# First expert's down-projection weights loaded ahead into attention and mixer buffers, with expert scratch buffers relocated

A Trainium2 kernel in raw Bass, reviewed for correctness before it was run.

## The reference

~~~python
import math
import jax, jax.numpy as jnp
from jax import lax
import numpy as np
D_MODEL = 1024
BATCH = 1
SEQ = 128
DEPTH = 2
DEC_BATCH = 1
DEC_SEQ = 512
PAST_LEN = 128
GRID_W = 64
D_CONV = 512
CONV_WIDTH = 31
N_HEADS = 4
HEAD_DIM = 64
V_DIM = 2 * HEAD_DIM
D_QK = N_HEADS * 2 * HEAD_DIM
D_ATTN = N_HEADS * V_DIM
D_MIX = D_CONV + D_ATTN
D_IN = 2 * D_CONV + 2 * D_QK + D_ATTN
N_EXPERTS = 16
EC_FACTOR = 2
D_EXPERT = 1024
ROPE_BASE = 10000.0
ROPE_AXIS = HEAD_DIM // 2
EPS = 1e-6
Q_BLOCK = 128
kernel_name = "hymba_conformer_diffattn_ec_dit_step"
def rms_norm(x, g):
    x32 = x.astype(jnp.float32)
    y = x32 * lax.rsqrt(jnp.mean(x32 * x32, axis=-1, keepdims=True) + EPS)
    return y.astype(x.dtype) * g
def modulation(cvec, w_mod, b_mod):
    m = jax.nn.silu(cvec) @ w_mod + b_mod
    return jnp.split(m, 6, axis=-1)
def axial_rope_tables(T):
    rows = T // GRID_W
    row = jnp.repeat(jnp.arange(rows, dtype=jnp.float32), GRID_W)
    col = jnp.tile(jnp.arange(GRID_W, dtype=jnp.float32), rows)
    inv = ROPE_BASE ** (-jnp.arange(0, ROPE_AXIS, 2, dtype=jnp.float32) / ROPE_AXIS)
    ar = row[:, None] * inv
    ac = col[:, None] * inv
    shp = (1, T, 1, 1, ROPE_AXIS // 2)
    return (jnp.cos(ar).reshape(shp), jnp.sin(ar).reshape(shp),
            jnp.cos(ac).reshape(shp), jnp.sin(ac).reshape(shp))
def rotate_half_pairs(x, cos, sin):
    n = x.shape[-1] // 2
    x1, x2 = x[..., :n], x[..., n:]
    cos = cos.astype(x.dtype)
    sin = sin.astype(x.dtype)
    return jnp.concatenate([x1 * cos - x2 * sin, x2 * cos + x1 * sin], axis=-1)
def apply_axial_rope(x, rope):
    cos_r, sin_r, cos_c, sin_c = rope
    return jnp.concatenate([rotate_half_pairs(x[..., :ROPE_AXIS], cos_r, sin_r),
                            rotate_half_pairs(x[..., ROPE_AXIS:], cos_c, sin_c)], axis=-1)
def diff_attention(q, k, v, lam):
    B, S = q.shape[0], q.shape[1]
    nb = S // Q_BLOCK
    qb = q.reshape(B, nb, Q_BLOCK, N_HEADS, 2, HEAD_DIM).transpose(1, 0, 2, 3, 4, 5)
    scale = HEAD_DIM ** -0.5
    def one_block(qi):
        s = jnp.einsum('bqhcd,bkhcd->bchqk', qi, k).astype(jnp.float32) * scale
        p = jax.nn.softmax(s, axis=-1)
        a = p[:, 0] - lam * p[:, 1]
        return jnp.einsum('bhqk,bkhv->bqhv', a.astype(v.dtype), v)
    o = lax.map(one_block, qb)
    return o.transpose(1, 0, 2, 3, 4).reshape(B, S, N_HEADS, V_DIM)
def conv_module(a, g, conv_w, conv_b, ln_g, ln_b):
    u = a * jax.nn.sigmoid(g)
    u = lax.conv_general_dilated(
        u, conv_w[:, None, :].astype(u.dtype), window_strides=(1,),
        padding=[(CONV_WIDTH // 2, CONV_WIDTH // 2)],
        dimension_numbers=('NWC', 'WIO', 'NWC'), feature_group_count=D_CONV) + conv_b
    u32 = u.astype(jnp.float32)
    mu = jnp.mean(u32, axis=-1, keepdims=True)
    var = jnp.mean((u32 - mu) ** 2, axis=-1, keepdims=True)
    un = ((u32 - mu) * lax.rsqrt(var + EPS)).astype(u.dtype) * ln_g + ln_b
    return jax.nn.silu(un)
def expert_choice(h, w_router, w_gate, w_up, w_down):
    B, T, D = h.shape
    C = EC_FACTOR * T // N_EXPERTS
    aff = jax.nn.softmax(jnp.einsum('btd,de->bte', h, w_router).astype(jnp.float32), axis=-1)
    gsel, idx = lax.top_k(aff.transpose(0, 2, 1), C)
    xs = jax.vmap(lambda hb, ib: hb[ib])(h, idx)
    hid = jax.nn.silu(jnp.einsum('becd,edf->becf', xs, w_gate)) * jnp.einsum('becd,edf->becf', xs, w_up)
    ye = jnp.einsum('becf,efd->becd', hid, w_down) * gsel[..., None].astype(h.dtype)
    return jax.vmap(lambda yb, ib: jnp.zeros((T, D), yb.dtype).at[ib.reshape(-1)].add(yb.reshape(-1, D)))(ye, idx)
def trunk_layer(x, cvec, layer_idx, rope, ctx_k, ctx_v, norm1_g, w_mod, b_mod, w_in, conv_w, conv_b,
                conv_ln_g, conv_ln_b, lambda_q1, lambda_k1, lambda_q2, lambda_k2, subln_g, w_out,
                norm2_g, w_router, w_gate, w_up, w_down):
    B, T, _ = x.shape
    sh1, sc1, g1, sh2, sc2, g2 = modulation(cvec, w_mod, b_mod)
    h = rms_norm(x, norm1_g) * (1 + sc1) + sh1
    z = h @ w_in
    conv_a, conv_g, q, k, v = jnp.split(
        z, [D_CONV, 2 * D_CONV, 2 * D_CONV + D_QK, 2 * D_CONV + 2 * D_QK], axis=-1)
    q = q.reshape(B, T, N_HEADS, 2, HEAD_DIM)
    k = k.reshape(B, T, N_HEADS, 2, HEAD_DIM)
    v = v.reshape(B, T, N_HEADS, V_DIM)
    if rope is None:
        keys, vals = k, v
    else:
        q = apply_axial_rope(q, rope)
        keys = jnp.concatenate([apply_axial_rope(k, rope), ctx_k.astype(k.dtype)], axis=1)
        vals = jnp.concatenate([v, ctx_v.astype(v.dtype)], axis=1)
    lam_init = 0.8 - 0.6 * math.exp(-0.3 * layer_idx)
    lam = (jnp.exp(jnp.sum(lambda_q1.astype(jnp.float32) * lambda_k1.astype(jnp.float32)))
           - jnp.exp(jnp.sum(lambda_q2.astype(jnp.float32) * lambda_k2.astype(jnp.float32))) + lam_init)
    o = diff_attention(q, keys, vals, lam)
    o = rms_norm(o, subln_g) * (1.0 - lam_init)
    mix = jnp.concatenate([conv_module(conv_a, conv_g, conv_w, conv_b, conv_ln_g, conv_ln_b),
                           o.reshape(B, T, D_ATTN)], axis=-1)
    x = x + g1 * (mix @ w_out)
    h2 = rms_norm(x, norm2_g) * (1 + sc2) + sh2
    x = x + g2 * expert_choice(h2, w_router, w_gate, w_up, w_down)
    return x, k, v
def setup_inputs(seed: int = 0) -> dict:
    key = jax.random.key(seed)
    ks = jax.random.split(key, 32)
    def nrm(k, shape, scale):
        return jax.random.normal(k, shape, jnp.float32) * scale
    gain = lambda k, shape: 1.0 + nrm(k, shape, 0.01)
    return {
        "x_prompt": nrm(ks[0], (BATCH, SEQ, D_MODEL), 1.0),
        "x_sample": nrm(ks[1], (DEC_BATCH, DEC_SEQ, D_MODEL), 1.0),
        "c": nrm(ks[2], (DEC_BATCH, D_MODEL), 1.0),
        "cache_k": nrm(ks[3], (DEC_BATCH, DEPTH, PAST_LEN, N_HEADS, 2, HEAD_DIM), 1.0),
        "cache_v": nrm(ks[4], (DEC_BATCH, DEPTH, PAST_LEN, N_HEADS, V_DIM), 1.0),
        "c_ctx": nrm(ks[5], (D_MODEL,), 1.0),
        "norm1_g": gain(ks[6], (DEPTH, D_MODEL)),
        "w_mod": nrm(ks[7], (DEPTH, D_MODEL, 6 * D_MODEL), 0.5 * D_MODEL ** -0.5),
        "b_mod": nrm(ks[8], (DEPTH, 6 * D_MODEL), 0.02),
        "w_in": nrm(ks[9], (DEPTH, D_MODEL, D_IN), D_MODEL ** -0.5),
        "conv_w": nrm(ks[10], (DEPTH, CONV_WIDTH, D_CONV), CONV_WIDTH ** -0.5),
        "conv_b": nrm(ks[11], (DEPTH, D_CONV), 0.02),
        "conv_ln_g": gain(ks[12], (DEPTH, D_CONV)),
        "conv_ln_b": nrm(ks[13], (DEPTH, D_CONV), 0.02),
        "lambda_q1": nrm(ks[14], (DEPTH, HEAD_DIM), 0.1),
        "lambda_k1": nrm(ks[15], (DEPTH, HEAD_DIM), 0.1),
        "lambda_q2": nrm(ks[16], (DEPTH, HEAD_DIM), 0.1),
        "lambda_k2": nrm(ks[17], (DEPTH, HEAD_DIM), 0.1),
        "subln_g": gain(ks[18], (DEPTH, V_DIM)),
        "w_out": nrm(ks[19], (DEPTH, D_MIX, D_MODEL), D_MIX ** -0.5),
        "norm2_g": gain(ks[20], (DEPTH, D_MODEL)),
        "w_router": nrm(ks[21], (DEPTH, D_MODEL, N_EXPERTS), D_MODEL ** -0.5),
        "w_gate": nrm(ks[22], (DEPTH, N_EXPERTS, D_MODEL, D_EXPERT), D_MODEL ** -0.5),
        "w_up": nrm(ks[23], (DEPTH, N_EXPERTS, D_MODEL, D_EXPERT), D_MODEL ** -0.5),
        "w_down": nrm(ks[24], (DEPTH, N_EXPERTS, D_EXPERT, D_MODEL), D_EXPERT ** -0.5),
        "final_norm_g": gain(ks[25], (D_MODEL,)),
    }
def reference(x_prompt, x_sample, c, cache_k, cache_v, c_ctx, norm1_g, w_mod, b_mod, w_in, conv_w,
              conv_b, conv_ln_g, conv_ln_b, lambda_q1, lambda_k1, lambda_q2, lambda_k2, subln_g,
              w_out, norm2_g, w_router, w_gate, w_up, w_down, final_norm_g):
    rope = axial_rope_tables(x_sample.shape[1])
    c_ctx_vec = c_ctx[None, None, :]
    c_lat = c[:, None, :]
    xp, xs = x_prompt, x_sample
    new_k, new_v = [], []
    for l in range(DEPTH):
        w = (norm1_g[l], w_mod[l], b_mod[l], w_in[l], conv_w[l], conv_b[l], conv_ln_g[l], conv_ln_b[l],
             lambda_q1[l], lambda_k1[l], lambda_q2[l], lambda_k2[l], subln_g[l], w_out[l], norm2_g[l],
             w_router[l], w_gate[l], w_up[l], w_down[l])
        xp, kp, vp = trunk_layer(xp, c_ctx_vec, l, None, None, None, *w)
        new_k.append(kp)
        new_v.append(vp)
        xs, _, _ = trunk_layer(xs, c_lat, l, rope, cache_k[:, l], cache_v[:, l], *w)
    y_prompt = rms_norm(xp, final_norm_g)
    y_sample = rms_norm(xs, final_norm_g)
    new_cache_k = jnp.stack(new_k, axis=1)
    new_cache_v = jnp.stack(new_v, axis=1)
    return (y_prompt, y_sample, new_cache_k, new_cache_v)
_drawn_inputs = setup_inputs
def setup_inputs(seed=0):
    import zlib
    import numpy as np
    out = dict(_drawn_inputs(seed))
    spreads = {}
    factors = {'norm1_g': 5.74,
     'conv_b': 6.766,
     'conv_ln_g': 8.0,
     'conv_ln_b': 8.0,
     'lambda_k2': 2.717,
     'subln_g': 8.0,
     'norm2_g': 6.4,
     'final_norm_g': 5.554}
    for name, (base, spread) in spreads.items():
        noise = np.random.default_rng([zlib.crc32(name.encode()), seed]).standard_normal(out[name].shape)
        drawn = base * np.exp(spread * noise) if base else spread * noise
        out[name] = __import__('jax').numpy.asarray(drawn.astype(out[name].dtype))
    for name, factor in factors.items():
        out[name] = (out[name] * factor).astype(out[name].dtype)
    return out
~~~

## The kernel before

This version passed the check below.

Parts that the change does not touch are left out, as marked.

~~~python
import math
from contextlib import ExitStack
import numpy as np
import concourse.bass as bass
from concourse import mybir
D = 1024
DEPTH = 2
N_CTX, N_LAT, PAST = 128, 512, 128
N_TOK = N_CTX + N_LAT
H, HD = 4, 64
VD = 2 * HD
D_CONV, TAPS = 512, 31
GRID_W = 64
ROPE_BASE, ROPE_AXIS = 10000.0, HD // 2
EXPERTS, D_EXP = 16, 1024
CAP_CTX, CAP_LAT = 2 * N_CTX // EXPERTS, 2 * N_LAT // EXPERTS
CAP = CAP_LAT + CAP_CTX
EPS = 1e-6
P = 128
KD = D // P
TILES = N_TOK // P
CH = D_CONV // P
HALO = TAPS // 2
U_LEN = HALO + N_CTX + HALO + N_LAT + HALO
C_LEN = N_CTX + HALO + N_LAT
LAT0 = N_CTX + HALO
BANK = 512
UNIT = KD * BANK
SLOTS = 6
MAP_STEP = BANK + 3 * P
MOD_ORDER = (0, 1, 2, 3, 4, 5, 10, 11, 6, 7, 8, 9)
MOD_FIRST = 4
BLK = BANK // P
HALF = P // 2
STRIP = P // 4
PROJ_ORDER = (0, 1, 3, 2, 4)
BLOCKS = 4 * BLK + TILES
BLOCK_LIST = ((0, 0), (1, 0), (0, 1), (1, 1), (0, 2), (0, 3), (1, 2), (1, 3)) + tuple(
    (i, b) for i in (2, 3) for b in range(BLK))
PROJ_SLOTS = ((0, 1), (2, 3))
MOD_SLOTS = ((2, 3), (1, 0))
UNIT_SLOTS = ((2, 3, 4, 5, 1, 0), (1, 0, 4, 5, 3, 2))
OUT_SLOTS = ((1, 0), (3, 2))
MOD_LIST = ([(0, m) for m in MOD_ORDER] + [(1, m) for m in MOD_ORDER[:MOD_FIRST]],
            [(1, m) for m in MOD_ORDER[MOD_FIRST:]])
MOD_EARLY = (MOD_FIRST, 0)
MOD_BLOCK = 8
ATT = TILES * H
OUT_TILES = (1, 2, 3, 4, 0)
# ... lines 50 to 55 left out
def build(nc, x_prompt, x_sample, c, cache_k, cache_v, c_ctx, norm1_g, w_mod, b_mod, w_in, conv_w, conv_b,
          conv_ln_g, conv_ln_b, lambda_q1, lambda_k1, lambda_q2, lambda_k2, subln_g, w_out, norm2_g,
          w_router, w_gate, w_up, w_down, final_norm_g, rope_cos, rope_sin,
          y_prompt, y_sample, new_cache_k, new_cache_v):
    f32, u32 = mybir.dt.float32, mybir.dt.uint32
    ALU, ACT = mybir.AluOpType, mybir.ActivationFunctionType
    AX = mybir.AxisListType.X
    lam_init = [0.8 - 0.6 * math.exp(-0.3 * l) for l in range(DEPTH)]
    ctx = ExitStack()
    with ctx:
        def sb(name, shape, dt=f32):
            return ctx.enter_context(nc.sbuf_tensor(name, shape, dt))
        def signal(name, per_layer=0, unit=1):
            return Signal(ctx.enter_context(nc.semaphore(name)), per_layer, unit)
        x_res = nc.dram_tensor("x_res", (N_TOK, D), f32, kind="Internal").ap()
        x_unit = nc.dram_tensor("x_unit", (N_TOK, D), f32, kind="Internal").ap()
        ring = sb("weight_ring", [P, SLOTS, UNIT])
        free_slots = ring[:, SLOTS - 2:SLOTS, :].rearrange("p s n -> p (s n)")
        mix = sb("mix", [P, KD, N_TOK])
        u_gate = sb("u_gate", [P, CH * U_LEN])
        u = u_gate[:, :].rearrange("p (c n) -> p c n", c=CH)
        gate1 = u_gate[:, 0:2 * D].rearrange("p (v n) -> p v n", v=2)
        qk = sb("qk", [P, 2, H, N_TOK])
        q_t, k_t = qk[:, 0], qk[:, 1]
        qk_flat = qk[:, :, :, :].rearrange("p a h n -> p (a h n)")
        picked = qk_flat[0:CAP, 0:D]
        added = qk_flat[0:CAP, 2 * D:3 * D]
        v_sb = sb("v_sb", [P, TILES * BANK])
        v_tok = v_sb[:, :].rearrange("p (t n) -> p t n", t=TILES)
        h2_t = v_sb[:, 0:D].rearrange("p (k n) -> p k n", k=KD)
        picked_t = v_sb[:, D:D + KD * CAP].rearrange("p (k n) -> p k n", k=KD)
        x_all = qk_flat.rearrange("p (t n) -> p t n", t=TILES)
        mix_flat = mix[:, :, :].rearrange("p k n -> p (k n)")
        hid = mix_flat[:, 0:KD * CAP].rearrange("p (k n) -> p k n", k=KD)
        silu_g = mix_flat[:, KD * CAP:2 * KD * CAP].rearrange("p (b n) -> p b n", b=2)
        result_t = mix_flat[:, 2 * KD * CAP:3 * KD * CAP].rearrange("p (k n) -> p k n", k=KD)
        x_tile = sb("x_tile", [P, 2, D])
        x_norm = sb("x_norm", [P, D])
        conv_tmp = sb("conv_tmp", [P, 2, C_LEN])
        key_rows = x_tile[:, 1, 0:BANK]
        acc = free_slots[:, 0:CH * C_LEN].rearrange("p (c n) -> p c n", c=CH)
        o = CH * C_LEN
        rope_tmp = free_slots[:, o:o + H * N_LAT].rearrange("p (b n) -> p b n", b=H)
        prob = free_slots[:, o:o + 4 * N_TOK].rearrange("p (b c n) -> p b c n", b=2, c=2)
        a_row = free_slots[:, o + 4 * N_TOK:o + 6 * N_TOK].rearrange("p (b n) -> p b n", b=2)
        a_col = free_slots[:, o + 6 * N_TOK:o + 7 * N_TOK]
        conv_rstd = rope_tmp[:, 0:2, :].rearrange("p b n -> p (b n)")[:, 0:C_LEN]
        gate1_cols = free_slots[:, 0:2 * D].rearrange("p (v k n) -> p v k n", v=2, k=KD)
        gate2_cols = free_slots[:, o + 7 * N_TOK:o + 7 * N_TOK + KD * CAP].rearrange("p (k n) -> p k n", k=KD)
        assert o + 7 * N_TOK + KD * CAP <= 2 * UNIT and 2 * D <= o
        o_tok = sb("o_tok", [P, 2, H, VD])
        o_sq = conv_tmp[:, 1, 0:BANK].rearrange("p (h n) -> p h n", h=H)
        cos_sb = sb("cos_sb", [P, N_LAT])
        sin_sb = sb("sin_sb", [P, N_LAT])
        past_k_t = sb("past_k_t", [P, DEPTH, H, PAST])
        past_v = sb("past_v", [P, DEPTH, H * VD])
        gate2 = sb("gate2", [CAP, D])
        scale2_x = sb("scale2_x", [P, KD, CAP])
        shift2_x = sb("shift2_x", [P, KD, CAP])
        ident = sb("ident", [P, P])
        ones = sb("ones", [P, P])
        conv_cols = sb("conv_cols", [P, DEPTH, TAPS * CH])
        par_cols = sb("par_cols", [P, DEPTH, C_ALL])
        cond_rows = free_slots[0:2 * KD, 0:P]
        conv_rows = free_slots[0:TAPS * CH, P:P + DEPTH * P].rearrange("p (l n) -> p l n", l=DEPTH)
        par_rows = free_slots[0:C_ALL, 3 * P:3 * P + DEPTH * P].rearrange("p (l n) -> p l n", l=DEPTH)
        past_k = x_norm[:, 0:DEPTH * BANK].rearrange("p (l n) -> p l n", l=DEPTH)
        o_tok_flat = o_tok[:, :, :, :].rearrange("p b h n -> p (b h n)")
        lam_rows = o_tok_flat[:, 0:DEPTH * 4 * HD].rearrange("p (l f n) -> p l f n", l=DEPTH, f=4)
        lam_prod = o_tok_flat[:, DEPTH * 4 * HD:DEPTH * 6 * HD].rearrange("p (l f n) -> p l f n", l=DEPTH, f=2)
        cond_silu = sb("cond_silu", [P, KD, STRIP])
        mod_rows = x_tile[:, 0, 0:BANK]
        pair_sum = sb("pair_sum", [P, 2])
        lam_e = sb("lam_e", [P, DEPTH, 2])
# ... lines 130 to 149 left out
        aff = sb("aff", [P, EXPERTS])
        pick_space = qk_flat[0:EXPERTS, 4 * D:4 * D + N_TOK + 3 * CAP]
        aff_t = pick_space[:, 0:N_TOK]
        top_v = pick_space[:, N_TOK:N_TOK + CAP]
# ... lines 154 to 157 left out
        ps = ctx.enter_context(nc.psum_tensor("ps", [P, 8, BANK], f32))
        consts_ready = signal("consts_ready")
        cond_loaded = signal("cond_loaded", unit=16)
        rows_loaded = signal("rows_loaded", unit=16)
        misc_loaded = signal("misc_loaded", unit=16)
        setup_transposed = signal("setup_transposed")
        setup_copied = signal("setup_copied")
        cond_ready = signal("cond_ready")
        lam_summed = signal("lam_summed")
        lam_exped = signal("lam_exped")
        lam_ready = signal("lam_ready")
        par_ready = signal("par_ready")
        past_transposed = signal("past_transposed")
        past_copied = signal("past_copied")
        proj_loaded = [signal(f"proj_loaded{b}", 3 - b, 16) for b in range(2)]
        mod_loaded = [signal(f"mod_loaded{s}", unit=16) for s in range(4)]
        out_loaded = [signal(f"out_loaded{b}", 1, 16) for b in range(2)]
        expert_loaded = [signal(f"expert_loaded{i}", EXPERTS, 16) for i in range(6)]
        expert_used = signal("expert_used", 6 * EXPERTS)
        mod_rows_done = signal("mod_rows_done", len(MOD_LIST[0]))
        mod_rows_copied = signal("mod_rows_copied", len(MOD_LIST[0]))
        mod_cols_done = signal("mod_cols_done", len(MOD_LIST[0]))
        mod1_ready = signal("mod1_ready", 1)
        mod2_ready = signal("mod2_ready", 1)
        tile_loaded = [signal(f"tile_loaded{t}", 1, 16) for t in range(TILES)]
        x_loaded = [signal(f"x_loaded{b}", 3 - b, 16) for b in range(2)]
        ssq_ready = signal("ssq_ready", 1)
        mean_sq_ready = signal("mean_sq_ready", 1)
        rstd_ready = signal("rstd_ready", 1)
        x_norm_ready = signal("x_norm_ready", TILES)
        x_transposed = signal("x_transposed", TILES)
        h_lo_ready = signal("h_lo_ready", TILES)
        h_hi_ready = signal("h_hi_ready", TILES)
        halo_zero = signal("halo_zero", 1)
        proj_done = signal("proj_done", BLOCKS)
# ... lines 193 to 222 left out
        o_mixed = signal("o_mixed", TILES)
        out_done = signal("out_done", TILES)
        out_lo_used = signal("out_lo_used", 1)
        x2_ready = signal("x2_ready", TILES)
        ssq2_ready = signal("ssq2_ready", TILES)
        mean_sq2_ready = signal("mean_sq2_ready", TILES)
        rstd2_ready = signal("rstd2_ready", TILES)
        residual_written = [signal("residual_written0", 3 + EXPERTS, 16), signal("residual_written1", 2, 16)]
        unit_row_ready = signal("unit_row_ready", TILES)
        unit_stored = signal("unit_stored", TILES, 16)
# ... lines 233 to 285 left out
        def _(sp):
            def rows8(w):
                return w.rearrange("(k p) n -> p k n", p=P)
            def proj_unit(l, i):
                sp.dma_start(ring[:, PROJ_SLOTS[l][i % 2], :].rearrange("p (k n) -> p k n", k=KD),
                             rows8(w_in[l])[:, :, PROJ_ORDER[i] * BANK:(PROJ_ORDER[i] + 1) * BANK])\
                  .then_inc(proj_loaded[i % 2].sem, 16)
            def mod_unit(l, u):
                layer, m = MOD_LIST[l][u]
                sp.dma_start(ring[:, mod_slot(l, u), :].rearrange("p (k n) -> p k n", k=KD),
                             rows8(w_mod[layer])[:, :, m * BANK:(m + 1) * BANK])\
                  .then_inc(mod_loaded[mod_slot(l, u)].sem, 16)
            def out_unit(l, half):
                sp.dma_start(ring[:, OUT_SLOTS[l][half], :].rearrange("p (k n) -> p k n", k=KD // 2),
                             rows8(w_out[l])[:, half * 4:half * 4 + 4, :]).then_inc(out_loaded[half].sem, 16)
            def expert_src(l, e, i):
                w, half = (w_gate, w_up)[i % 2] if i < 4 else w_down, i // 2 if i < 4 else i - 4
                return w[l, e].rearrange("(k p) n -> p k n", p=P)[:, half * 4:half * 4 + 4, :]
            def expert_unit(l, e, i):
                sp.dma_start(ring[:, UNIT_SLOTS[l][i], :].rearrange("p (k n) -> p k n", k=KD // 2), expert_src(l, e, i))\
                  .then_inc(expert_loaded[i].sem, 16)
            sp.dma_start(cond_rows[0:KD, :], c_ctx.rearrange("(k p) -> k p", p=P)).then_inc(cond_loaded.sem, 16)
            sp.dma_start(cond_rows[KD:2 * KD, :], c[0].rearrange("(k p) -> k p", p=P)).then_inc(cond_loaded.sem, 16)
            for l in range(DEPTH):
                first, units = MOD_EARLY[l], len(MOD_LIST[l])
                for u in range(first):
                    mod_unit(l, u)
                for i in range(2):
                    if l == 0:
                        sp.wait_ge(*mod_rows_done.at(l, i + 1))
                    else:
                        sp.wait_ge(*expert_used.at(l - 1, 6 * (EXPERTS - 1) + i + 1))
                    proj_unit(l, i)
                for u in range(first, first + 2):
                    if l == 0:
                        sp.wait_ge(*mod_rows_done.at(l, u - 1))
                    else:
                        sp.wait_ge(*expert_used.at(l - 1, 6 * (EXPERTS - 1) + 5 + u))
                    mod_unit(l, u)
                for i in range(2, 4):
                    sp.wait_ge(*proj_done.at(l, block_no(i - 2, BLK - 1) + 1))
                    proj_unit(l, i)
                for n in range(MOD_BLOCK, BLOCKS):
                    u = mod_at(l, n)
                    if u is not None and u + 2 < units:
                        sp.wait_ge(*mod_rows_done.at(l, u + 1))
                        mod_unit(l, u + 2)
                    if n == 3 * BLK - 1:
                        sp.wait_ge(*proj_done.at(l, n + 1))
                        proj_unit(l, 4)
                    if n == 4 * BLK - 1:
                        sp.wait_ge(*proj_done.at(l, n + 1))
                        out_unit(l, 0)
                sp.wait_ge(*proj_done.at(l, BLOCKS))
                out_unit(l, 1)
                for i in range(6):
                    if i < 2:
                        sp.wait_ge(*mod_rows_done.at(l, units - 1 + i))
                    elif i == 2:
                        sp.wait_ge(*pv_done.at(l, ATT))
                        sp.wait_ge(*gates_transposed.at(l, 2))
                    elif i == 4:
                        sp.wait_ge(*out_lo_used.at(l, 1))
                    elif i == 5:
                        sp.wait_ge(*out_done.at(l, TILES))
                    expert_unit(l, 0, i)
                with sp.Fori(1, EXPERTS) as e:
                    for i in range(6):
                        sp.wait_ge(*expert_used.at(l, e * 6 + (i - 5)))
                        expert_unit(l, e, i)
        @block.tensor
        def _(pe):
            pe.wait_ge(*consts_ready.at(0, 2))
            pe.wait_ge(*cond_loaded.at(0, 2))
            nc.tensor.transpose(ps[:, 0, 0:2 * KD], cond_rows, ident[0:2 * KD, 0:2 * KD])\
              .then_inc(setup_transposed.sem, 1)
            pe.wait_ge(*rows_loaded.at(0, 8))
            for l in range(DEPTH):
                nc.tensor.transpose(ps[:, 7, l * TAPS * CH:(l + 1) * TAPS * CH], conv_rows[:, l, :],
                                    ident[0:TAPS * CH, 0:TAPS * CH])
                o = DEPTH * TAPS * CH + l * C_ALL
                last = nc.tensor.transpose(ps[:, 7, o:o + C_ALL], par_rows[:, l, :], ident[0:C_ALL, 0:C_ALL])
# ... lines 368 to 375 left out
            def modulation_rows(l, u):
                pe.wait_ge(mod_loaded[mod_slot(l, u)].sem, 16 * mod_loads(l, u))
                if l + u > 0:
                    pe.wait_ge(*mod_rows_copied.at(l, u))
                w = ring[:, mod_slot(l, u), :].rearrange("p (k n) -> p k n", k=KD)
                for k in range(KD):
                    c = k % 4
# ... lines 383 to 385 left out
            def modulation_cols(l, u):
                pe.wait_ge(*mod_rows_copied.at(l, u + 1))
                for b in range(BLK):
                    col = 2 * (u * BLK + b)
                    last = nc.tensor.matmul(ps[:, 7, col:col + 2], mod_rows[:, tokens(b)], pair_sum[:],
                                            start=True, stop=True)
                last.then_inc(mod_cols_done.sem, 1)
            def block_modulation(l, n):
# ... lines 394 to 408 left out
            for l in range(DEPTH):
# ... lines 410 to 421 left out
                for n, (i, b) in enumerate(BLOCK_LIST):
                    if b == 0:
                        pe.wait_ge(*proj_loaded[i % 2].at(l, i // 2 + 1))
                    w = ring[:, PROJ_SLOTS[l][i % 2], :].rearrange("p (k n) -> p k n", k=KD)
                    if n >= 3:
                        pe.wait_ge(*proj_copied.at(l, n - 2))
# ... lines 428 to 443 left out
                def conv_squares():
                    for j in range(CH):
# ... lines 446 to 448 left out
                        for c0, c1, bank in ((LAT0, C_LEN, 5), (0, N_CTX, 3)):
                            last = nc.tensor.matmul(ps[:, bank, 0:c1 - c0], ones[:], conv_tmp[:, j % 2, c0:c1],
                                                    start=(j == 0), stop=(j == CH - 1))
                        last.then_inc(square_used.sem, 1)
# ... lines 453 to 455 left out
                pe.wait_ge(*proj_loaded[0].at(l, 3))
                w = ring[:, PROJ_SLOTS[l][0], :].rearrange("p (k n) -> p k n", k=KD)
                for t in range(TILES):
                    n = 4 * BLK + t
# ... lines 460 to 476 left out
                def scores(s):
# ... lines 478 to 483 left out
                    if t == 0:
                        for m in range(2):
                            last = nc.tensor.matmul(dst[:, m, :], q[m], k[m][:, 0:N_CTX], start=True, stop=True)
                    else:
                        past = [past_k_t[m * HD:(m + 1) * HD, l, h, :] for m in range(2)]
# ... lines 489 to 520 left out
                def o_transposes(t):
                    pe.wait_ge(*o_normed.at(l, t + 1))
                    for h in range(H):
                        last = nc.tensor.transpose(ps[:, 6, tokens(h)], o_tok[:, t % 2, h, :], ident[:])
                    last.then_inc(o_transposed.sem, 1)
                pe.wait_ge(*centred.at(l, CH))
# ... lines 527 to 546 left out
                def out_tile(i, k0, k1):
# ... lines 548 to 550 left out
                    for k in range(k0, k1):
                        if i == 0 and k % 4 == 0:
                            pe.wait_ge(*out_loaded[k // 4].at(l, 1))
                        w = ring[:, OUT_SLOTS[l][k // 4], :].rearrange("p (k n) -> p k n", k=KD // 2)
                        for n in range(2):
                            last = nc.tensor.matmul(ps[:, 2 * (i % 2) + n, :], mix[:, k, tokens(t)],
                                                    w[:, k % 4, n * BANK:(n + 1) * BANK],
                                                    start=(k == 0), stop=(k == KD - 1))
                        if i == TILES - 1 and k == 3:
                            last.then_inc(out_lo_used.sem, 1)
                    if k1 == KD:
                        last.then_inc(out_done.sem, 1)
                def x2_transposes(i):
                    pe.wait_ge(*unit_row_ready.at(l, i + 1))
# ... lines 565 to 615 left out
                pe.wait_ge(*result_taken.at(l, 1))
                def picked_transposes(e):
                    pe.wait_ge(*gathered.at(l, e + 1))
                    for k in range(KD):
                        last = nc.tensor.transpose(ps[:, 6 + k // 4, (k % 4) * CAP:(k % 4 + 1) * CAP],
                                                   picked[:, tokens(k)], ident[0:CAP, 0:CAP])
                    last.then_inc(picked_transposed.sem, 1)
                def gate_up(e):
                    pe.wait_ge(*picked_ready.at(l, e + 1))
                    for i in range(4):
                        pe.wait_ge(*expert_loaded[i].at(l, e + 1))
                        w = ring[:, UNIT_SLOTS[l][i], :].rearrange("p (k n) -> p k n", k=KD // 2)
                        for f in range(KD):
                            for kk in range(KD // 2):
                                k = (i // 2) * (KD // 2) + kk
                                for c in range(2):
                                    o = f * P + c * HALF
                                    last = nc.tensor.matmul(
                                        ps[c * HALF:(c + 1) * HALF, 2 * (i % 2) + f // BLK,
                                           f % BLK * CAP:(f % BLK + 1) * CAP],
                                        w[:, kk, o:o + HALF], picked_t[:, k, :],
                                        start=(k == 0 and f % BLK == 0), stop=(k == KD - 1 and f % BLK == BLK - 1))
                        last.then_inc(expert_used.sem, 1)
                def down(e):
                    for half in range(2):
                        pe.wait_ge(*expert_loaded[4 + half].at(l, e + 1))
                        pe.wait_ge(*hid_ready.at(l, 2 * e + half + 1))
                        w = ring[:, UNIT_SLOTS[l][4 + half], :].rearrange("p (k n) -> p k n", k=KD // 2)
                        for d in range(KD):
                            for kk in range(KD // 2):
                                k = half * (KD // 2) + kk
                                for c in range(2):
                                    o = d * P + c * HALF
                                    last = nc.tensor.matmul(
                                        ps[c * HALF:(c + 1) * HALF, 4 + d // BLK, d % BLK * CAP:(d % BLK + 1) * CAP],
                                        w[:, kk, o:o + HALF], hid[:, k, :],
                                        start=(k == 0 and d % BLK == 0), stop=(k == KD - 1 and d % BLK == BLK - 1))
                            if half == 1 and d == BLK - 1:
                                last.then_inc(result_lo_done.sem, 1)
                        last.then_inc(expert_used.sem, 1)
                def result_transposes(e):
                    pe.wait_ge(*picked_scaled.at(l, e + 2))
                    for k in range(KD):
                        if k % BLK == 0:
                            pe.wait_ge(*result_copied.at(l, 2 * e + k // BLK + 1))
                        last = nc.tensor.transpose(ps[0:CAP, 6 + k // BLK, tokens(k % BLK)], result_t[:, k, :], ident[:])
                    last.then_inc(result_back.sem, 1)
                picked_transposes(0)
                with nc.Fori(0, EXPERTS, engines=[mybir.EngineType.PE], hint_back_edge=True) as e:
                    gate_up(e)
                    pe.wait_ge(*result_taken.at(l, e + 1))
                    picked_transposes(e + 1)
                    down(e)
                    result_transposes(e)
        @block.scalar
        def _(act):
            for src, at in ((b_mod, C_BMOD), (norm1_g, C_N1), (norm2_g, C_N2), (conv_b, C_CB),
                            (conv_ln_g, C_LG), (conv_ln_b, C_LB), (subln_g, C_SUB)):
                n = src.shape[1] // P
                act.dma_start(par_rows[at:at + n, :, :], src.rearrange("l (k p) -> k l p", p=P))\
                   .then_inc(rows_loaded.sem, 16)
            act.dma_start(conv_rows, conv_w.rearrange("l t (k p) -> (t k) l p", p=P)).then_inc(rows_loaded.sem, 16)
            act.wait_ge(*consts_ready.at(0, 2))
            act.wait_ge(*setup_transposed.at(0, 1))
            nc.scalar.activation(cond_silu[:, :, 0:2].rearrange("p k v -> p v k"),
                                 ps[:, 0, 0:2 * KD].rearrange("p (v k) -> p v k", v=2), ACT.Silu)\
              .then_inc(cond_ready.sem, 1)
            def copy_mod_rows(l, u):
# ... lines 684 to 687 left out
            for l in range(DEPTH):
# ... lines 689 to 697 left out
                for t in range(TILES):
                    act.wait_ge(*tile_loaded[t].at(l, 1))
                    last = nc.scalar.activation(mix_flat[:, t * D:(t + 1) * D], x_all[:, t, :], ACT.Square,
                                               accum_out=ssq[:, t:t + 1])
                last.then_inc(ssq_ready.sem, 1)
# ... lines 703 to 709 left out
                for n, (i, b) in enumerate(BLOCK_LIST):
                    lat, con = ps[:, 2 * (n % 3), :], ps[:, 2 * (n % 3) + 1, 0:N_CTX]
                    act.wait_ge(*proj_done.at(l, n + 1))
                    if i == 0:
# ... lines 714 to 716 left out
                        last = nc.scalar.activation(u[:, b, HALO:HALO + N_CTX], con, ACT.Copy)
                    elif i == 1:
                        if b >= 2:
                            act.wait_ge(*glu_ready.at(l, b - 1))
                        nc.scalar.activation(conv_tmp[:, b % 2, LAT0:C_LEN], lat, ACT.Sigmoid)
                        last = nc.scalar.activation(conv_tmp[:, b % 2, 0:N_CTX], con, ACT.Sigmoid)
                    else:
                        dst, scale = (k_t, 1.0) if i == 2 else (q_t, HD ** -0.5)
# ... lines 725 to 729 left out
                def square_conv():
                    for j in range(CH):
# ... lines 732 to 734 left out
                        for c0, c1 in ((0, N_CTX), (LAT0, C_LEN)):
                            last = nc.scalar.activation(conv_tmp[:, j % 2, c0:c1], acc[:, j, c0:c1], ACT.Square)
                        last.then_inc(squared.sem, 1)
                def conv_std():
# ... lines 739 to 841 left out
                with act.Fori(0, EXPERTS) as e:
                    for half in range(2):
                        act.wait_ge(*expert_used.at(l, e * 6 + 3))
                        nc.scalar.activation(silu_g[:, half, :].rearrange("p (f n) -> p f n", f=BLK),
                                             halves(half), ACT.Silu)\
                          .then_inc(silu_ready.sem, 1)
                    for half in range(2):
                        if half == 0:
                            act.wait_ge(*result_lo_done.at(l, e + 1))
                        else:
                            act.wait_ge(*expert_used.at(l, e * 6 + 6))
                        nc.scalar.activation(result_t[:, half * BLK:(half + 1) * BLK, :], halves(4 + half), ACT.Copy)\
                          .then_inc(result_copied.sem, 1)
# ... lines 855 to 866 left out
        def _(dve):
# ... lines 868 to 902 left out
            for l in range(DEPTH):
                def take_mod(at, layer, units):
                    lo, n = units[0] * BLK, len(units) * BLK
                    bias = par_cols[:, layer, C_BMOD + lo:C_BMOD + lo + n].unsqueeze(2).to_broadcast([P, n, 2])
# ... lines 907 to 997 left out
                first, units = MOD_EARLY[l], len(MOD_LIST[l])
                dve.wait_ge(*mod_cols_done.at(l, units))
                take_mod(first, l, MOD_ORDER[4:6])
                take_mod(first + 2, l, MOD_ORDER[6:8])
# ... lines 1002 to 1069 left out
                def x2(i):
                    dve.wait_ge(*out_done.at(l, i + 1))
                    if i == 0:
                        dve.wait_ge(*gates_ready.at(l, 1))
# ... lines 1074 to 1158 left out
                def gated_hidden(e):
                    for half in range(2):
                        dve.wait_ge(*expert_used.at(l, e * 6 + 4))
                        dve.wait_ge(*silu_ready.at(l, e * 2 + half + 1))
                        nc.vector.tensor_tensor(hid[:, half * BLK:(half + 1) * BLK, :],
                                                silu_g[:, half, :].rearrange("p (f n) -> p f n", f=BLK),
                                                halves(2 + half), ALU.mult).then_inc(hid_ready.sem, 1)
                def gated_result(e):
                    dve.wait_ge(*result_back.at(l, e + 1))
                    dve.wait_ge(*residual_written[0].at(l, e + 3))
                    nc.vector.scalar_tensor_tensor(added, ps[0:CAP, 6:8, :].rearrange("p b n -> p (b n)"),
                                                   gsel[:, bass.ds(e, 1)], gate2[:], ALU.mult, ALU.mult)\
                      .then_inc(result_taken.sem, 1)
                modulate_picked(0)
                with dve.Fori(0, EXPERTS) as e:
                    gated_hidden(e)
                    modulate_picked(e + 1)
# ... lines 1176 to 1186 left out
        def _(pool):
# ... lines 1188 to 1192 left out
            def own(n):
                pool.wait_ge(pool_step.sem, n)
            def inv_sqrt(dst, src, ready):
                nc.gpsimd.tensor_tensor(dst, src, neg_half[:, 0:src.shape[1]], ALU.pow).then_inc(ready.sem, 1)
# ... lines 1197 to 1202 left out
            nc.gpsimd.memset(ones[:], 1.0).then_inc(consts_ready.sem, 1)
            def load_x(dst, l, t, loaded):
                src = input_rows(t) if l == 0 else x_res[tokens(t), :]
                pool.dma_start(dst, src).then_inc(loaded.sem, 16)
            def load_misc():
                for l in range(DEPTH):
                    for f, src in enumerate((lambda_q1, lambda_k1, lambda_q2, lambda_k2)):
                        pool.dma_start(lam_rows[:, l, f, :], src[l:l + 1, :].to_broadcast([P, HD]))\
                            .then_inc(misc_loaded.sem, 16)
                    pool.dma_start(past_k[:, l, :], cache_k[0, l].rearrange("t h c d -> t (h c d)"))\
                        .then_inc(misc_loaded.sem, 16)
                    pool.dma_start(past_v[:, l, :], cache_v[0, l].rearrange("t h d -> t (h d)"))\
                        .then_inc(misc_loaded.sem, 16)
                    pool.dma_start(router[:, l], w_router[l].rearrange("(k p) e -> p k e", p=P))\
                        .then_inc(misc_loaded.sem, 16)
                pool.dma_start(cos_sb[:], rope_cos).then_inc(misc_loaded.sem, 16)
                pool.dma_start(sin_sb[:], rope_sin).then_inc(misc_loaded.sem, 16)
            for l in range(DEPTH):
                for t in range(TILES):
                    load_x(x_all[:, t, :], l, t, tile_loaded[t])
                pool.wait_ge(*mean_sq_ready.at(l, 1))
                inv_sqrt(rstd[:, 0:TILES], mean_sq[:, 0:TILES], rstd_ready)
                for at in (0, HALO + N_CTX, U_LEN - HALO):
                    last = nc.gpsimd.memset(u[:, :, at:at + HALO], 0.0)
                last.then_inc(halo_zero.sem, 1)
                if l == 0:
                    load_misc()
                pool.wait_ge(*mod_cols_done.at(l, len(MOD_LIST[l])))
                load_x(x_tile[:, 0, :], l, OUT_TILES[0], x_loaded[0])
                pool.wait_ge(*cache_stored.at(l, 2))
                load_x(x_tile[:, 1, :], l, OUT_TILES[1], x_loaded[1])
                def o_inv_sqrt(t):
                    pool.wait_ge(*o_mean_sq_ready.at(l, t + 1))
                    inv_sqrt(o_rstd[:, t % 2, :], o_ss[:, t % 2, :], o_rstd_ready)
                for t in range(TILES):
                    o_inv_sqrt(t)
                for i in range(TILES):
                    b = i % 2
                    pool.wait_ge(*x2_ready.at(l, i + 1))
                    pool.dma_start(x_res[tokens(OUT_TILES[i]), :], x_tile[:, b, :])\
                        .then_inc(residual_written[b].sem, 16)
                    pool.wait_ge(*mean_sq2_ready.at(l, i + 1))
                    inv_sqrt(rstd[:, TILES:TILES + 1], mean_sq[:, TILES:TILES + 1], rstd2_ready)
                    if i + 2 < TILES:
                        pool.wait_ge(*residual_written[b].at(l, i // 2 + 1))
                        pool.wait_ge(*unit_row_ready.at(l, i + 1))
                        load_x(x_tile[:, b, :], l, OUT_TILES[i + 2], x_loaded[b])
                def gather(e):
                    if e > 0:
                        pool.wait_ge(*picked_transposed.at(l, e))
                    at = e % EXPERTS
                    nc.gpsimd.indirect_dma_start(
                        out=picked, out_offset=None, in_=x_unit,
                        in_offset=bass.IndirectOffsetOnAxis(ap=row_idx[:, at:at + 1], axis=0))\
                      .then_inc(gathered.sem, 16)
                pool.wait_ge(*result_taken.at(l, 1))
                pool.wait_ge(*unit_stored.at(l, TILES))
                gather(0)
                if l == DEPTH - 1:
                    pool.dma_start(h2_t.rearrange("p k n -> p (k n)"),
                                   final_norm_g.rearrange("(a n) -> a n", a=1).to_broadcast([P, D]))\
                        .then_inc(gain_loaded.sem, 16)
                gather(1)
                pool.wait_ge(*residual_written[1].at(l, 2))
                for e in range(EXPERTS):
                    pool.wait_ge(*residual_written[0].at(l, 3 + e))
                    pool.wait_ge(*result_taken.at(l, e + 2))
                    nc.gpsimd.indirect_dma_start(
                        out=x_res, out_offset=bass.IndirectOffsetOnAxis(ap=row_idx[:, e:e + 1], axis=0),
                        in_=added, in_offset=None, compute_op=ALU.add)\
                      .then_inc(residual_written[0].sem, 16)
                    if e + 2 <= EXPERTS:
                        gather(e + 2)
                pool.wait_ge(*residual_written[0].at(l, 3 + EXPERTS))
            for t in range(TILES):
                load_x(x_all[:, t, :], DEPTH, t, tile_loaded[t])
            pool.wait_ge(*mean_sq_ready.at(DEPTH, 1))
            inv_sqrt(rstd[:, 0:TILES], mean_sq[:, 0:TILES], rstd_ready)
_INS = ['x_prompt', 'x_sample', 'c', 'cache_k', 'cache_v', 'c_ctx', 'norm1_g', 'w_mod', 'b_mod', 'w_in', 'conv_w',
        'conv_b', 'conv_ln_g', 'conv_ln_b', 'lambda_q1', 'lambda_k1', 'lambda_q2', 'lambda_k2', 'subln_g', 'w_out',
        'norm2_g', 'w_router', 'w_gate', 'w_up', 'w_down', 'final_norm_g']
_OUTS = [((1, N_CTX, D), 'float32'), ((1, N_LAT, D), 'float32'), ((1, DEPTH, N_CTX, H, 2, HD), 'float32'),
# ... lines 1285 to 1293 left out
def kernel(**inputs):
    import numpy as _np
    import concourse.bacc as _bacc
    from concourse import mybir as _mybir
    from concourse.bass_utils import run_bass_kernel_spmd as _run
    nc = _bacc.Bacc("TRN2", target_bir_lowering=False, num_devices=1)
    given = {name: _np.ascontiguousarray(inputs[name]) for name in _INS}
    given["rope_cos"], given["rope_sin"] = rope_constants()
    arrays, args = {}, []
    for name, a in given.items():
        arrays[f"in_{name}_dram"] = a
        args.append(nc.dram_tensor(f"in_{name}_dram", a.shape, _mybir.dt.from_np(a.dtype), kind="ExternalInput").ap())
    for i, (shape, dtype) in enumerate(_OUTS):
        dt = _mybir.dt.from_np(_np.dtype(dtype))
        args.append(nc.dram_tensor(f"out_{i}_dram", shape, dt, kind="ExternalOutput").ap())
# ... lines 1309 to 1312 left out
~~~

## The change

The change lets weight streaming run further ahead at the start of the expert phase. The first expert's two down-projection units go into the spare query/key and mixer storage (`extra_slots`), so the two ring slots they used can take the second expert's down units early. The gather, scatter, SiLU and result buffers move to `x_tile`, `conv_tmp` and `o_tok` to clear that storage. The first trip of the tensor engine's expert loop is peeled, and the load counts are adjusted to match.

~~~diff
--- before.py
+++ after.py
@@ -77,20 +77,18 @@
         gate1 = u_gate[:, 0:2 * D].rearrange("p (v n) -> p v n", v=2)
         qk = sb("qk", [P, 2, H, N_TOK])
         q_t, k_t = qk[:, 0], qk[:, 1]
         qk_flat = qk[:, :, :, :].rearrange("p a h n -> p (a h n)")
-        picked = qk_flat[0:CAP, 0:D]
-        added = qk_flat[0:CAP, 2 * D:3 * D]
         v_sb = sb("v_sb", [P, TILES * BANK])
         v_tok = v_sb[:, :].rearrange("p (t n) -> p t n", t=TILES)
         h2_t = v_sb[:, 0:D].rearrange("p (k n) -> p k n", k=KD)
         picked_t = v_sb[:, D:D + KD * CAP].rearrange("p (k n) -> p k n", k=KD)
         x_all = qk_flat.rearrange("p (t n) -> p t n", t=TILES)
         mix_flat = mix[:, :, :].rearrange("p k n -> p (k n)")
         hid = mix_flat[:, 0:KD * CAP].rearrange("p (k n) -> p k n", k=KD)
-        silu_g = mix_flat[:, KD * CAP:2 * KD * CAP].rearrange("p (b n) -> p b n", b=2)
-        result_t = mix_flat[:, 2 * KD * CAP:3 * KD * CAP].rearrange("p (k n) -> p k n", k=KD)
+        extra_slots = [qk_flat[:, 0:UNIT], mix_flat[:, D:D + UNIT]]
         x_tile = sb("x_tile", [P, 2, D])
+        picked, added = x_tile[0:CAP, 0, :], x_tile[0:CAP, 1, :]
         x_norm = sb("x_norm", [P, D])
         conv_tmp = sb("conv_tmp", [P, 2, C_LEN])
         key_rows = x_tile[:, 1, 0:BANK]
         acc = free_slots[:, 0:CH * C_LEN].rearrange("p (c n) -> p c n", c=CH)
@@ -103,8 +101,10 @@
         gate1_cols = free_slots[:, 0:2 * D].rearrange("p (v k n) -> p v k n", v=2, k=KD)
         gate2_cols = free_slots[:, o + 7 * N_TOK:o + 7 * N_TOK + KD * CAP].rearrange("p (k n) -> p k n", k=KD)
         assert o + 7 * N_TOK + KD * CAP <= 2 * UNIT and 2 * D <= o
         o_tok = sb("o_tok", [P, 2, H, VD])
+        silu_g = conv_tmp[:, :, :].rearrange("p b n -> p (b n)")[:, 0:KD * CAP].rearrange("p (b n) -> p b n", b=2)
+        result_t = o_tok[:, :, :, :].rearrange("p b h n -> p (b h n)")[:, 0:KD * CAP].rearrange("p (k n) -> p k n", k=KD)
         o_sq = conv_tmp[:, 1, 0:BANK].rearrange("p (h n) -> p h n", h=H)
         cos_sb = sb("cos_sb", [P, N_LAT])
         sin_sb = sb("sin_sb", [P, N_LAT])
         past_k_t = sb("past_k_t", [P, DEPTH, H, PAST])
@@ -171,10 +171,11 @@
         past_copied = signal("past_copied")
         proj_loaded = [signal(f"proj_loaded{b}", 3 - b, 16) for b in range(2)]
         mod_loaded = [signal(f"mod_loaded{s}", unit=16) for s in range(4)]
         out_loaded = [signal(f"out_loaded{b}", 1, 16) for b in range(2)]
-        expert_loaded = [signal(f"expert_loaded{i}", EXPERTS, 16) for i in range(6)]
+        expert_loaded = [signal(f"expert_loaded{i}", EXPERTS - i // 4, 16) for i in range(6)]
         expert_used = signal("expert_used", 6 * EXPERTS)
+        first_down_loaded = [signal(f"first_down_loaded{h}", 1, 16) for h in range(2)]
         mod_rows_done = signal("mod_rows_done", len(MOD_LIST[0]))
         mod_rows_copied = signal("mod_rows_copied", len(MOD_LIST[0]))
         mod_cols_done = signal("mod_cols_done", len(MOD_LIST[0]))
         mod1_ready = signal("mod1_ready", 1)
@@ -303,8 +304,11 @@
                 return w[l, e].rearrange("(k p) n -> p k n", p=P)[:, half * 4:half * 4 + 4, :]
             def expert_unit(l, e, i):
                 sp.dma_start(ring[:, UNIT_SLOTS[l][i], :].rearrange("p (k n) -> p k n", k=KD // 2), expert_src(l, e, i))\
                   .then_inc(expert_loaded[i].sem, 16)
+            def first_down_unit(l, half):
+                sp.dma_start(extra_slots[half].rearrange("p (k n) -> p k n", k=KD // 2), expert_src(l, 0, 4 + half))\
+                  .then_inc(first_down_loaded[half].sem, 16)
             sp.dma_start(cond_rows[0:KD, :], c_ctx.rearrange("(k p) -> k p", p=P)).then_inc(cond_loaded.sem, 16)
             sp.dma_start(cond_rows[KD:2 * KD, :], c[0].rearrange("(k p) -> k p", p=P)).then_inc(cond_loaded.sem, 16)
             for l in range(DEPTH):
                 first, units = MOD_EARLY[l], len(MOD_LIST[l])
@@ -337,20 +341,25 @@
                         sp.wait_ge(*proj_done.at(l, n + 1))
                         out_unit(l, 0)
                 sp.wait_ge(*proj_done.at(l, BLOCKS))
                 out_unit(l, 1)
-                for i in range(6):
+                for i in range(4):
                     if i < 2:
                         sp.wait_ge(*mod_rows_done.at(l, units - 1 + i))
                     elif i == 2:
                         sp.wait_ge(*pv_done.at(l, ATT))
                         sp.wait_ge(*gates_transposed.at(l, 2))
-                    elif i == 4:
-                        sp.wait_ge(*out_lo_used.at(l, 1))
-                    elif i == 5:
-                        sp.wait_ge(*out_done.at(l, TILES))
                     expert_unit(l, 0, i)
-                with sp.Fori(1, EXPERTS) as e:
+                first_down_unit(l, 0)
+                sp.wait_ge(*out_lo_used.at(l, 1))
+                expert_unit(l, 1, 4)
+                sp.wait_ge(*out_done.at(l, TILES))
+                first_down_unit(l, 1)
+                expert_unit(l, 1, 5)
+                for i in range(4):
+                    sp.wait_ge(*expert_used.at(l, i + 1))
+                    expert_unit(l, 1, i)
+                with sp.Fori(2, EXPERTS) as e:
                     for i in range(6):
                         sp.wait_ge(*expert_used.at(l, e * 6 + (i - 5)))
                         expert_unit(l, e, i)
         @block.tensor
@@ -635,13 +644,13 @@
                                            f % BLK * CAP:(f % BLK + 1) * CAP],
                                         w[:, kk, o:o + HALF], picked_t[:, k, :],
                                         start=(k == 0 and f % BLK == 0), stop=(k == KD - 1 and f % BLK == BLK - 1))
                         last.then_inc(expert_used.sem, 1)
-                def down(e):
+                def down(e, loaded, units):
                     for half in range(2):
-                        pe.wait_ge(*expert_loaded[4 + half].at(l, e + 1))
+                        pe.wait_ge(*loaded[half])
                         pe.wait_ge(*hid_ready.at(l, 2 * e + half + 1))
-                        w = ring[:, UNIT_SLOTS[l][4 + half], :].rearrange("p (k n) -> p k n", k=KD // 2)
+                        w = units[half].rearrange("p (k n) -> p k n", k=KD // 2)
                         for d in range(KD):
                             for kk in range(KD // 2):
                                 k = half * (KD // 2) + kk
                                 for c in range(2):
@@ -660,13 +669,18 @@
                             pe.wait_ge(*result_copied.at(l, 2 * e + k // BLK + 1))
                         last = nc.tensor.transpose(ps[0:CAP, 6 + k // BLK, tokens(k % BLK)], result_t[:, k, :], ident[:])
                     last.then_inc(result_back.sem, 1)
                 picked_transposes(0)
-                with nc.Fori(0, EXPERTS, engines=[mybir.EngineType.PE], hint_back_edge=True) as e:
+                gate_up(0)
+                picked_transposes(1)
+                down(0, [first_down_loaded[half].at(l, 1) for half in range(2)], extra_slots)
+                result_transposes(0)
+                with nc.Fori(1, EXPERTS, engines=[mybir.EngineType.PE], hint_back_edge=True) as e:
                     gate_up(e)
                     pe.wait_ge(*result_taken.at(l, e + 1))
                     picked_transposes(e + 1)
-                    down(e)
+                    down(e, [expert_loaded[4 + half].at(l, e) for half in range(2)],
+                         [ring[:, UNIT_SLOTS[l][4 + half], :] for half in range(2)])
                     result_transposes(e)
         @block.scalar
         def _(act):
             for src, at in ((b_mod, C_BMOD), (norm1_g, C_N1), (norm2_g, C_N2), (conv_b, C_CB),
@@ -1256,15 +1270,16 @@
                         in_offset=bass.IndirectOffsetOnAxis(ap=row_idx[:, at:at + 1], axis=0))\
                       .then_inc(gathered.sem, 16)
                 pool.wait_ge(*result_taken.at(l, 1))
                 pool.wait_ge(*unit_stored.at(l, TILES))
+                pool.wait_ge(*residual_written[0].at(l, 3))
+                pool.wait_ge(*residual_written[1].at(l, 2))
                 gather(0)
                 if l == DEPTH - 1:
                     pool.dma_start(h2_t.rearrange("p k n -> p (k n)"),
                                    final_norm_g.rearrange("(a n) -> a n", a=1).to_broadcast([P, D]))\
                         .then_inc(gain_loaded.sem, 16)
                 gather(1)
-                pool.wait_ge(*residual_written[1].at(l, 2))
                 for e in range(EXPERTS):
                     pool.wait_ge(*residual_written[0].at(l, 3 + e))
                     pool.wait_ge(*result_taken.at(l, e + 2))
                     nc.gpsimd.indirect_dma_start(
~~~

## The check

The check is the build for the chip, then a run in the instruction-level simulator with its race detector on. The run must end, and the outputs must be finite and agree with the reference within bounds. The ways it can end:

A. it passes
B. a data race: two accesses to the same memory (SBUF, PSUM or DRAM) that nothing orders, a PSUM bank conflict among them
C. a semaphore race: a wait that different increments can meet, or an increment or clear that is not ordered with a wait and can change what the wait sees
D. deadlock or hang: instructions wait on each other for ever, whether the build finds the cycle, the simulator stops, or the run times out
E. NaN or inf turns up in an output or on the way
F. wrong values: finite, but they differ from the reference by more than the check allows
G. a read of memory that was never written or still holds another tile's data, or an access out of bounds
H. the build refuses the kernel: no space, an operand or instruction that the hardware rules do not allow, or a check of the builder such as low-precision accumulation
I. the chip stops the program with an error

## The review, before the run

**Layout.** `qk_flat` has 2·4·640 = 5120 columns. `extra_slots[0]` takes 0..4095, and `pick_space` starts at `4 * D` = 4096 and ends at 4976, so they do not meet. `mix_flat` also has 5120 columns: `hid` takes 0..639 and `extra_slots[1]` takes 1024..5119. `silu_g` needs 640 of the 1310 columns of `conv_tmp`, and `result_t` needs 640 of the 1024 of `o_tok`. The new views follow the tensors they view, their shapes match, and no SBUF is added.

**`extra_slots[0]`, written by SP DMA.** The write follows `pv_done.at(l, ATT)`. The scores that read `q_t` and `k_t` come earlier on the tensor engine than the last PV product. The key-cache transposes must also come earlier, because Pool waits for `cache_stored` before `o_inv_sqrt`, which the output transposes need. `down(0)` waits for `first_down_loaded`. The next writer is the next layer's `x_all` load, behind `residual_written[0].at(l, 3 + EXPERTS)` and so behind `down(0)`.

This is the place that deserves the least trust. An elided activation that used idle `qk` columns as scratch for the second norm's squares would race with this DMA. No visible view other than `q_t`, `k_t` and `x_all` remains on that range.

**`extra_slots[1]`.** The write follows `out_done.at(l, TILES)`, after the last matmul that reads `mix`. The next layer's squares into `mix_flat` wait for `tile_loaded`, far behind `down(0)`.

**`picked` in `x_tile[:, 0]`.** `gather(0)` now waits for `unit_stored`, `residual_written[0]` = 3 and `residual_written[1]` = 2. Tiles 0, 2, 4 and tiles 1, 3 give exactly those counts. The unit row is made from the residual tile, so `unit_stored` also covers the norm's reads. The extra `gather(16)` is consumed by `picked_transposes(16)` before `result_transposes(15)`. Next-layer `mod_rows` writes wait for later tensor-engine work.

**`added` in `x_tile[:, 1]`.** `gated_result(0)` names only `residual_written[0]`, but the other half is ordered too. Pool waits for `residual_written[1]` before `gather(0)`, whose completion leads through the transposes and expert work to `result_back`. The moved wait starts this chain. Later trips wait for `residual_written[0].at(l, e + 3)`, which covers the previous scatter. The final scatter finishes before the next layer loads, so `key_rows` is safe.

**`silu_g` and `result_t`.** Their earlier users finish before the expert phase. Reuse from trip to trip keeps the old chain: `hid_ready` precedes `down(e)`, and `result_transposes(e)` precedes `gate_up(e + 1)`.

**Counts.**
- `expert_loaded[0..3]` gets 16 loads per layer and `expert_loaded[4..5]` gets 15, matching `EXPERTS - i // 4`. The tensor engine waits with `at(l, e)` for e = 1..15; in layer 1 that is 16·(15 + e).
- `first_down_loaded` gets one load and one wait per layer.
- `expert_used` still rises by 6 + 15·6 = 96. Expert 1's units 0..3 wait for 1..4. Expert 2's units 4 and 5 wait for 11 and 12, expert 1's two down uses. The next layer's waits 91, 92, 95 and 96 stay right.
- No two loads on one `expert_loaded` semaphore are in flight together.

**Ring slots.** In layer 0, unit 4 uses slot 1 (output half 0) and unit 5 uses slot 0 (half 1). In layer 1 they use slots 3 and 2. `out_lo_used` and `out_done` guard the right ones.

**Progress and PSUM.** The peeled trip keeps the order gate/up, next transposes, down, result transposes. Its missing wait for `result_taken.at(l, 1)` is already made before `picked_transposes(0)`. SP issues every first-expert load before it waits for `expert_used`, so there is no cycle. Banks 6 and 7 are reused only after `picked_ready`, as before.

**Numerics.** `expert_src(l, 0, 4 + half)` selects the same weight rows, and start and stop flags are unchanged.

Chances: A 0.81, B 0.10, C 0.02, D 0.02, E 0.01, F 0.02, G 0.01, H 0.01, I 0.00.

Forecast: A

## The result

The version passed the check. It also gave the right result on a Trainium2 chip.

## An earlier try

An earlier version of this change failed with a data race:

~~~text
RaceCondition: Single-core race (core 0)
WRITE(x_tile) without proper synchronization with prior op READ(x_tile) that updates residual_written0 to 48, but this WRITE only waited on residual_written0 >= 32. Both are SDMA packets (numbered per (queue, engine) ring, over the whole run, in the order their producers registered them): prior is packets on SWDGE queue 0 (qPoolDynamic) engines 0,1,2,3,4,5,6,7,8,9,10,11,12,13,14,15 (#30 on engine 0); current is packets on SWDGE queue 0 (qPoolDynamic) engines 0,1,2,3,4,5,6,7,8,9,10,11,12,13,14,15 (#31 on engine 0): the two DMAs spray these bytes over their engines differently (or the simulator  [cut]
Prior Instruction I-6996 :  PL DMACopy wait:S[x2_ready]>=5 out=[dt.float32@x_res_set:[[1024, 128], [1, 1024]]] in=[dt.float32@x_tile_set:[[2048, 128], [1, 1024]]] queue=qPoolDynamic mode=Copy oob_is_err=True cce_op=AluOpType.bypass single_packet=False ant_dge_precooked=False  update:S[residual_written0]+=16
[cut]
~~~

From that version to this one:

~~~diff
--- before.py
+++ after.py
@@ -1265,25 +1265,26 @@
                     if e > 0:
                         pool.wait_ge(*picked_transposed.at(l, e))
                     at = e % EXPERTS
                     nc.gpsimd.indirect_dma_start(
                         out=picked, out_offset=None, in_=x_unit,
                         in_offset=bass.IndirectOffsetOnAxis(ap=row_idx[:, at:at + 1], axis=0))\
                       .then_inc(gathered.sem, 16)
                 pool.wait_ge(*result_taken.at(l, 1))
                 pool.wait_ge(*unit_stored.at(l, TILES))
+                pool.wait_ge(*residual_written[0].at(l, 3))
+                pool.wait_ge(*residual_written[1].at(l, 2))
                 gather(0)
                 if l == DEPTH - 1:
                     pool.dma_start(h2_t.rearrange("p k n -> p (k n)"),
                                    final_norm_g.rearrange("(a n) -> a n", a=1).to_broadcast([P, D]))\
                         .then_inc(gain_loaded.sem, 16)
                 gather(1)
-                pool.wait_ge(*residual_written[1].at(l, 2))
                 for e in range(EXPERTS):
                     pool.wait_ge(*residual_written[0].at(l, 3 + e))
                     pool.wait_ge(*result_taken.at(l, e + 2))
                     nc.gpsimd.indirect_dma_start(
                         out=x_res, out_offset=bass.IndirectOffsetOnAxis(ap=row_idx[:, e:e + 1], axis=0),
                         in_=added, in_offset=None, compute_op=ALU.add)\
                       .then_inc(residual_written[0].sem, 16)
                     if e + 2 <= EXPERTS:
                         gather(e + 2)
~~~

## Which parts matter

Each of these was run through the same check:

- the change without its part at lines 1260 to 1266 (from `gather(0)`) of the kernel before: failed with a data race ("RaceCondition: Single-core race (core 0) / WRITE(x_tile) without proper synchronization with prior op READ(x_tile) that updates residual_written0 to 48, but this WRITE only waited on residual_written0 >= 32. Both are SDMA packets (numbered per (queue, engine) ring, over the whole run, in the order their producers registered them): prior is packets on SWDGE queue 0 (qPoolDynamic) engines 0,1,2,3,4,5,6,7,8,9,10,11,12,13,14,15 (#30 on engine 0); current is packets on SWDGE queue 0 (qPoolDynamic) engines 0,1,2,3,4,5,6,7,8,9,10,11,12,13,14,15 (#31 on engine 0")

## Why

**`picked` over row 0 of `x_tile`.** The runs decide this place. The change puts `picked` in `x_tile[0:CAP, 0, :]`, the row from which Pool stores residual tiles. The store loop runs i = 0..4 with `b = i % 2`, so row 0 is stored at i = 0, 2 and 4, which brings `residual_written[0]` to 16, 32 and 48 in layer 0.

Inside that loop Pool waits for a store only under `if i + 2 < TILES:`. The last such wait on row 0 is at i = 2, for `at(l, 2)`, which is 32. The store at i = 4 is issued and not waited for, and the next Pool DMA in code order is `gather(0)`, which writes row 0.

The report of the earlier try says the same. The prior read waits for `x2_ready` >= 5 and updates `residual_written0` to 48, while the write "only waited on residual_written0 >= 32".

`unit_stored` does not replace the missing wait. It says that the unit rows reached `x_unit`, and nothing about the residual store's own read of `x_tile`. The added line `pool.wait_ge(*residual_written[0].at(l, 3))` does. Before the change `picked` lay in `qk_flat`, so the wait for 3 could stand later, at the first scatter.

**`added` over row 1.** `gated_result` waits only for `result_back` and `residual_written[0]`, yet it now writes the row stored at i = 1 and 3. With `pool.wait_ge(*residual_written[1].at(l, 2))` before `gather(0)`, the order runs from that wait through the gather, `picked_transposes(0)`, the expert work and `result_transposes(0)` to `result_back`. In its old place, after `gather(1)`, the wait orders Pool's scatter but not this Vector write.

No run separates the two waits. The run without the part restores both old positions, and the report names only row 0. The new wait on `residual_written[0]` with the other left in place: not run.

**The weight slots in `qk` and `mix`.** `UNIT` is 4096. `qk_flat[:, 0:UNIT]` therefore ends where `pick_space` begins (`4 * D`), and `mix_flat[:, D:D + UNIT]` begins at 1024, past the 640 columns of `hid`. The first is loaded after `pv_done.at(l, ATT)`, the second after `out_done.at(l, TILES)`. A start of 0 in `mix_flat` would have put weights under `hid` (not run).

**Counts.** Down units now arrive 15 times a layer on `expert_loaded[4]` and `[5]`, as `EXPERTS - i // 4` states, and the loop waits with `at(l, e)` for e = 1..15. Had the per-layer count stayed 16, layer 1 would ask for 17 loads at e = 1. Only 16 would have come, because the next waits for `expert_used` 11, which the stuck `down(1)` has yet to give. That would be a deadlock (not run).

**Ring slots and the peeled trip.** Expert 1's down units go into slots that expert 0 no longer uses. `out_lo_used` and `out_done` guard them, and half 0 shares its slot with unit 4 in both layers. The peeled trip drops the wait for `result_taken.at(l, 1)`, which already stands before `picked_transposes(0)`.

The earlier users of `conv_tmp` and `o_tok` lie partly in omitted lines. There the evidence is the clean run of the race detector.

## On a chip

This version was also right on a Trainium2 chip, but a clean detector run speaks of order, and no chip run of the earlier try is shown, so whether its overlap would have corrupted data there is open. The Trainium skill's page "DMA: Bandwidth & Descriptors" says that nothing orders DMAs across the 16 engines and that the completion semaphore is the ordering a kernel has, so the missing wait was a real gap even though both transfers came from Pool.

## The review in hindsight

The forecast of A was right. The deciding step was "`gather(0)` now waits for `unit_stored`, `residual_written[0]` = 3 and `residual_written[1]` = 2. Tiles 0, 2, 4 and tiles 1, 3 give exactly those counts." The run without those lines failed on the first of these counts, 32 against 48. Tracing `added` back through `gather(0)` to the moved wait is also sound by the code, though no run isolates it.

One flaw remains. The doubt about `extra_slots[0]` concerned omitted lines, and the passing run reported no race there. But "Banks 6 and 7 are reused only after `picked_ready`" names one of three guards: `picked_transposes(e + 1)` in the loop also needs `result_taken.at(l, e + 1)`, and `result_transposes(e)` needs `picked_scaled.at(l, e + 2)`. The conclusion stands, but the reason given is incomplete.

## What to carry to other kernels

When a scratch buffer is moved onto storage that an outgoing DMA reads, find the last store from it and check that a wait for that store's full count is ordered before the first new write, on whichever engine makes that write. A store loop that waits only when it will refill the buffer leaves the final store from each buffer without a wait in the loop. A semaphore for other data made from the same buffer and stored from another engine's queue does not by itself cover the store's read, and two DMAs issued by one engine that spray these bytes over their engines differently are not ordered by sharing that engine.
